# A change to a kernel

A Trainium2 kernel in raw Bass. Each change is traced through the code before it is run; then its result is given, and at the end why.

## The inputs

From the reference program:

~~~python
D_MODEL = 1024
BATCH = 1
SEQ = 512
DEPTH = 1
N_FOURIER_GROUPS = 4
FOURIER_GROUP_DIM = 128
FOURIER_WIDTH = N_FOURIER_GROUPS * FOURIER_GROUP_DIM
DIL_PATTERNS = ((128, 1), (512, 4), (2048, 16))
N_DIL_GROUPS = 3
HEADS_PER_DIL_GROUP = 4
DIL_HEAD_DIM = 64
DIL_HEADS = N_DIL_GROUPS * HEADS_PER_DIL_GROUP
DIL_WIDTH = DIL_HEADS * DIL_HEAD_DIM
DIL_OUT_WIDTH = HEADS_PER_DIL_GROUP * DIL_HEAD_DIM
MEM_LEN = 256
MEM_HEADS = 4
MEM_HEAD_DIM = 128
MEM_WIDTH = MEM_HEADS * MEM_HEAD_DIM
N_BRANCHES = 3
COL_A_END = FOURIER_WIDTH
COL_B_END = COL_A_END + 3 * DIL_WIDTH
COL_C_END = COL_B_END + MEM_WIDTH
COL_TOTAL = COL_C_END + N_BRANCHES * D_MODEL
REL_BUCKETS = 32
REL_MAX_DIST = 1024
PEER_HEADS = 8
PEER_KEYS = 128
PEER_EXPERTS = PEER_KEYS * PEER_KEYS
PEER_QUERY_DIM = 128
PEER_HALF = PEER_QUERY_DIM // 2
PEER_TOPK = 16
PEER_CHUNK = 128
ALPHA = (2.0 * DEPTH) ** 0.25
BETA = (8.0 * DEPTH) ** -0.25
LN_EPS = 1e-5
NEG_INF = -1e30
_drawn_inputs = setup_inputs
def setup_inputs(seed: int = 0) -> dict:
    key = jax.random.key(seed)
    ks = jax.random.split(key, 24)
    f32 = jnp.float32
    def nrm(k, shape, scale):
        return jax.random.normal(k, shape, f32) * scale
    return {
        "x": nrm(ks[0], (BATCH, SEQ, D_MODEL), 1.0),
        "mem": nrm(ks[1], (BATCH, MEM_LEN, D_MODEL), 1.0),
        "rel_bias": nrm(ks[2], (REL_BUCKETS, DIL_HEADS), 0.5),
        "ln0_g": 1.0 + nrm(ks[3], (D_MODEL,), 0.02),
        "ln0_b": nrm(ks[4], (D_MODEL,), 0.02),
        "w_in": nrm(ks[5], (DEPTH, D_MODEL, COL_TOTAL), D_MODEL ** -0.5),
        "b_in": nrm(ks[6], (DEPTH, COL_TOTAL), 0.02),
        "w_a": nrm(ks[7], (DEPTH, FOURIER_WIDTH, D_MODEL), FOURIER_WIDTH ** -0.5),
        "w_b": nrm(ks[8], (DEPTH, DIL_OUT_WIDTH, D_MODEL), DIL_OUT_WIDTH ** -0.5),
        "w_c": nrm(ks[9], (DEPTH, MEM_WIDTH, D_MODEL), MEM_WIDTH ** -0.5),
        "w_mem_kv": nrm(ks[10], (DEPTH, D_MODEL, 2 * MEM_WIDTH), D_MODEL ** -0.5),
        "w_o": nrm(ks[11], (DEPTH, D_MODEL, D_MODEL), BETA * D_MODEL ** -0.5),
        "ln1_g": 1.0 + nrm(ks[12], (DEPTH, D_MODEL), 0.02),
        "ln1_b": nrm(ks[13], (DEPTH, D_MODEL), 0.02),
        "w_pq": nrm(ks[14], (DEPTH, D_MODEL, PEER_HEADS * PEER_QUERY_DIM), D_MODEL ** -0.5),
        "sub_keys1": nrm(ks[15], (DEPTH, PEER_KEYS, PEER_HALF), PEER_HALF ** -0.5),
        "sub_keys2": nrm(ks[16], (DEPTH, PEER_KEYS, PEER_HALF), PEER_HALF ** -0.5),
        "u_tab": nrm(ks[17], (DEPTH, PEER_EXPERTS, D_MODEL), D_MODEL ** -0.5),
        "v_tab": nrm(ks[18], (DEPTH, PEER_EXPERTS, D_MODEL), BETA),
        "ln2_g": 1.0 + nrm(ks[19], (DEPTH, D_MODEL), 0.02),
        "ln2_b": nrm(ks[20], (DEPTH, D_MODEL), 0.02),
    }
def setup_inputs(seed=0):
    import zlib
    import numpy as np
    out = dict(_drawn_inputs(seed))
    spreads = {}
    factors = {'b_in': 3.191, 'ln2_g': 2.836, 'ln2_b': 2.949}
    for name, (base, spread) in spreads.items():
        noise = np.random.default_rng([zlib.crc32(name.encode()), seed]).standard_normal(out[name].shape)
        drawn = base * np.exp(spread * noise) if base else spread * noise
        out[name] = __import__('jax').numpy.asarray(drawn.astype(out[name].dtype))
    for name, factor in factors.items():
        out[name] = (out[name] * factor).astype(out[name].dtype)
    return out
~~~

## The kernel

This version passes the check below. Parts that the changes do not touch are left out, as marked.

~~~python
from contextlib import ExitStack
import math
import numpy as np
import concourse.bass as bass
from concourse import mybir
F32 = mybir.dt.float32
F32R = mybir.dt.float32r
F16 = mybir.dt.float16
U32 = mybir.dt.uint32
I32 = mybir.dt.int32
ALU = mybir.AluOpType
ACT = mybir.ActivationFunctionType
AX = mybir.AxisListType
P = 128
D = 1024
SEQ = 512
TILES = SEQ // P
EVEN, ODD = SEQ // 2 + 1, SEQ // 2 - 1
GT = 2
GW = GT * P
DK = D // P
MEM = 256
CHUNK = 256
RING = 4
LATE_RING = 3
BANKS = 8
BUCKETS = 32
DIL_HEADS = 4
HD = 64
DELTAS = 2 * P
TABLES = 2 * TILES - 1 + 2
BETA_CUTS = [0, 512, 1024, 1536, 1792, 2048, 2304]
BETA_GROUP = [0, 0, 0, 0, 1, 2]
SCALE_B = HD ** -0.5
SCALE_C = 128 ** -0.5
ALPHA = 2.0 ** 0.25
EPS = 1e-5
RSQRT_GUESS = float(0x5F3759DF)
HEADS = 8
TOPK = 16
KEYS = 128
LOWEST = -3.0e38
GROUPS = ((0,), (1, 2, 3))
WIDTHS = tuple(len(tiles) * P for tiles in GROUPS)
GATHER = (0, 1)
DENSE = (2, 3)
DN = len(DENSE) * HEADS
GN = len(GATHER) * HEADS
STEPS = DN + GN
ROWS = 5
TAB_RING = 3
KEY_ROWS = KEYS
CHUNKS = 2
CW = KEYS // CHUNKS
BT = 8
BI = 4
BATCHES = GW // BT
LAG = TOPK + 9
PAIRS_IN = GN * TOPK + LAG
TOP_AT = 6
GATE_UP = 2.0 ** 15
ACT_LAG = 2
YO_PAIRS, TAIL_PAIRS = 44, 48
TOP_PAIRS = 8
NORM_PAIRS = 6
REST_PAIRS = 26
TOP_LATE, TOP_SOON = 46, 53
X_PAIRS = (4, 0)
V_PAIRS = (108, PAIRS_IN - TAIL_PAIRS - NORM_PAIRS - TOP_PAIRS - REST_PAIRS - sum(X_PAIRS) - 108)
KEPT = 2 * BT
GRP = 8
GATED_LAG = 4
FIRST_TOPS = 6
TOP_PAIR = {TOPK * (s - 2) + TOP_AT: s for s in range(2, GN)}
TOP_PAIR = {TOP_LATE if s == 4 else TOP_SOON if s == 5 else TOPK * 5 if s == 7 else p: s for p, s in TOP_PAIR.items()}
YO_UNITS = 24
HELD, EXP_AT = 48, 40
ZA, QK, VV, QC, GA = range(0, 2), range(2, 8), range(8, 11), range(11, 13), range(13, 25)
SPLIT = list(QK) + list(QC)
PAIRS = TILES * DIL_HEADS
BRANCH_ORDER = [(2 * jj + i, b) for jj in range(DK // 2) for b in range(3) for i in range(2)]
BRANCH_AT = {key: n for n, key in enumerate(BRANCH_ORDER)}
SIGS = 4
EARLY_GATES = 2
EARLY_NEXT = 8
def tail_pairs(n):
    if n < YO_UNITS:
        return max(0, YO_PAIRS * (n - FIRST_TOPS) // (YO_UNITS - 1 - FIRST_TOPS))
    return min(TAIL_PAIRS, YO_PAIRS + (n + 1 - YO_UNITS) // 2)
def chunk_pairs(c):
    return TAIL_PAIRS + NORM_PAIRS + TOP_PAIRS + REST_PAIRS + (X_PAIRS[0] + V_PAIRS[0] if c else 0)
def x_pairs(c, b):
    return chunk_pairs(c) + X_PAIRS[c] * b // BATCHES
def v_pairs(c, i):
    return x_pairs(c, BATCHES) + V_PAIRS[c] * i // CW
class Units:
    def __init__(self):
        self.index, self.bank, self.reader, self.ordinal, self.before = {}, {}, {}, {}, {}
        self.emptied = {"act": 0, "dve": 0}
        self.owner = [None] * BANKS
        self.turn = 0
    def add(self, key, reader, bank=None, width=1):
        if bank is None:
            bank, self.turn = self.turn, (self.turn + 1) % BANKS
        self.before[key] = {self.owner[b] for b in range(bank, bank + width)} - {None}
        for b in range(bank, bank + width):
            self.owner[b] = key
        self.index[key], self.bank[key], self.reader[key] = len(self.index), bank, reader
        self.emptied[reader] += 1
        self.ordinal[key] = self.emptied[reader]
def gate_units(g):
    gates = []
    for n in range(0, len(BRANCH_ORDER), 2):
        two = BRANCH_ORDER[n:n + 2]
        gates += [(("G", g, j, b), "act") for j, b in two] + [(("Yo", g, j, b), "dve") for j, b in two]
    return gates
def out_units(g):
    return [(("WO", g, c, r), "dve") for c in range(4) for r in range(len(GROUPS[g]))]
def score_units(g, n):
    return [(("SC", g, n, part), "act") for part in range(len(score_tiles(g)))]
def score_tiles(g):
    return (DENSE, GROUPS[1][0:1]) if g else (GROUPS[0],)
def query_units(g):
    out = [(("h1T", tile, q), "act") for tile in GROUPS[g] for q in range(2)]
    for n in range(HEADS):
        out.append((("Q", g, n), "act"))
        if n >= 1:
            out += score_units(g, n - 1)
    return out + score_units(g, HEADS - 1)
def tail_units():
    first, second = gate_units(0), gate_units(1)
    return (first + out_units(0) + second[:EARLY_NEXT] + query_units(0) + second[EARLY_NEXT:] + out_units(1)
            + query_units(1))
# ... lines 134 to 202 left out
def chunk_of(key):
    what, g = key[0:2]
    if what == "h1T":
        return None
    if what == "G":
        return "in", GA[0] + 4 * key[3] + key[2] // 2, g
    if what == "Yo":
        return "abc"[key[3]], key[2] // 2, g
    if what == "WO":
        return "o", key[2], g
    return ("pq", key[2] // 2, g) if what == "Q" else None
# ... lines 214 to 236 left out
def build(nc, x, mem, rel_bias, ln0_g, ln0_b, w_in, b_in, w_a, w_b, w_c, w_mem_kv, w_o,
          ln1_g, ln1_b, w_pq, sub_keys1, sub_keys2, u_tab, v_tab, ln2_g, ln2_b,
          c_onehot, c_mask, c_chan, c_cos, c_sin, u_cols, out):
    beta_dram = nc.dram_tensor("beta_rows", [DIL_HEADS * TABLES, DELTAS], F32).ap()
    beta_copies = nc.dram_tensor("beta_copies", [DIL_HEADS * TABLES, P, DELTAS], F32).ap()
    gates_kept = nc.dram_tensor("gates_kept", [CW // GRP, P, GW // KEPT, GRP * KEPT], F32).ap()
    h_kept = nc.dram_tensor("h_kept", [P, GT * D], F32).ap()
    tile_rows = lambda t: t[0].rearrange("(m r) d -> r m d", r=TILES)
    x_rows, out_rows = tile_rows(x), tile_rows(out)
# ... lines 246 to 248 left out
    with ctx:
        def sb(name, shape, dt=F32):
            return ctx.enter_context(nc.sbuf_tensor(name, shape, dt))
        def sem(name):
            return ctx.enter_context(nc.semaphore(name))
        K = 256
        def parts_at(name, kb, size, k):
            with nc.sbuf_tensor(f"below_{name}", [P, kb * K], F32), nc.sbuf_tensor(name, [P, size * K], F32R) as t:
                return t[:].rearrange("p (k n) -> p k n", k=k)
# ... lines 258 to 263 left out
        def at(kb, size):
            return arena[:, kb * K:(kb + size) * K]
# ... lines 266 to 273 left out
        qT = at(61, 3).rearrange("p (b s) -> p b s", b=2)
        scores = [at(170, 16).rearrange("p (s k) -> p s k", s=GN), at(88, 16).rearrange("p (s k) -> p s k", s=DN)]
        u_ring = at(104, 4 * ROWS).rearrange("p (j d) -> p j d", j=ROWS)
        v_ring = at(124, 4 * ROWS).rearrange("p (j d) -> p j d", j=ROWS)
        ut_ring = at(144, 4 * TAB_RING).rearrange("p (j k e) -> p j k e", j=TAB_RING, k=DK)
# ... lines 279 to 282 left out
        hots = onehots.rearrange("p (b g x e t) -> p b g x e t", b=2, g=BT // BI, x=2, t=BI)
        hotg_1 = sb("hotg_1", [P, 2 * KEYS * BT], F16)
        hotg = [t.rearrange("p (g i e t) -> p g i e t", g=BT // BI, i=2, t=BI)
                for t in (vt_ring[:, TAB_RING - 1, :].bitcast(F16), hotg_1[:])]
# ... lines 287 to 290 left out
        zT = at(106, 32).rearrange("p (t s) -> p t s", t=16)
        kT = at(138, 4).rearrange("p (t s) -> p t s", t=4)
        vm = at(142, 4).rearrange("p (m n) -> p m n", m=2)
        v_sb = at(94, 12).rearrange("p (r n) -> p r n", r=TILES)
        B0 = DIL_HEADS * TABLES * P
        bias = arena[:, 66 * K:66 * K + B0].rearrange("p (h j m) -> p h j m", h=DIL_HEADS, j=TABLES)
        prob = at(84, 8).rearrange("p (b k) -> p b k", b=2)
        probT = at(178, 8).rearrange("p (b j q) -> p b j q", b=2, j=8)
        zaT = at(66, 8).rearrange("p (g s) -> p g s", g=4)
        pq = at(74, 16).rearrange("p (r g c) -> p r g c", r=TILES, g=4)
        cos_t = arena[:, 106 * K:106 * K + TILES * EVEN].rearrange("p (r n) -> p r n", r=TILES)
        sin_t = arena[:, 111 * K:111 * K + TILES * ODD].rearrange("p (r n) -> p r n", r=TILES)
        memT = zT[:, 8:12, :].rearrange("p a (b m) -> p (a b) m", m=MEM)
        mem_sb = zT[:, 12:16, :].rearrange("p (m a) b -> p m (a b)", m=2)
        onehot = zT[0:BUCKETS, 0:5, :].rearrange("p a b -> p (a b)")[:, 0:TABLES * DELTAS]
        mask = hT[0:DIL_HEADS, 0:5, :].rearrange("p a b -> p (a b)")[:, 0:TABLES * DELTAS]
        beta = at(56, 10)[0:DIL_HEADS, 0:TABLES * DELTAS]
        o = [o_0, o_1]
        h_back = u_ring[:, 0:GT, :]
        iota_w = at(182, 2).bitcast(U32).rearrange("p (e t) -> p e t", t=BI)
        ident = sb("ident", [P, P])
        KK = sb("KK", [P, 2 * P])
        bT = sb("bT", [P, 50])
        early = sb("early", [P, 768 + 256 + 128 + 128 + 12])
        v_bias, chan = early[:, 0:768], early[:, 768:1024]
        keys, b_rows = early[:, 1024:1152], early[0:50, 1152:1280]
        relb = early[0:BUCKETS, 1280:1292]
        stats = sb("stats", [P, GT, 2, 6])
        moments = sb("moments", [P, TILES, 2])
        rs = sb("rs", [P, 5, TILES])
        mx, nm = sb("mx", [P, 2, 3]), sb("nm", [P, 2, 2])
        sums, rinv = sb("sums", [P, 2, 2]), sb("rinv", [P, 2, 2])
        s12b = early[:, 0:256]
        cand = early[:, 256:512].rearrange("p (a b) -> p a b", a=TOPK)
        candb = early[:, 512:768].rearrange("p (a b) -> p a b", a=TOPK)
        pick = early[:, 768:1280].rearrange("p (x k a) -> p x k a", x=2, k=TOPK)
        v12, i12 = sb("v12", [P, 2, TOPK]), sb("i12", [P, 2, TOPK], U32)
        best, pos = sb("best", [P, STEPS, TOPK]), sb("pos", [P, TOPK], U32)
        ab = sb("ab", [P, 2, TOPK], U32)
        iota_f, iota_u = sb("iota_f", [P, TOPK]), sb("iota_u", [P, TOPK], U32)
        iota_x = sb("iota_x", [P, KEYS, BI], F16)
        e12 = sb("e12", [P, 2, TOPK])
        keys_of = sb("keys_of", [P, 2, DN, TOPK])
        experts = sb("experts", [P, GN, TOPK], U32)
        neg_max = sb("neg_max", [P, STEPS])
        gate, gate_sum = sb("gate", [P, STEPS, TOPK]), sb("gate_sum", [P, STEPS])
# ... lines 337 to 341 left out
        ps = ctx.enter_context(nc.psum_tensor("ps", [P, BANKS, 512], F32))
        y_ps = ps[:, 2:6, :].rearrange("p (r a) b -> p r (a b)", r=GT)
        x_in, mem_in, small_in = sem("x_in"), sem("mem_in"), sem("small_in")
        gain_in, ln2_in = sem("gain_in"), sem("ln2_in")
# ... lines 346 to 357 left out
        u_used, v_used = sem("u_used"), sem("v_used")
        ut_landed = [sem(f"ut_landed{j}") for j in range(TAB_RING)]
        vt_landed = [sem(f"vt_landed{j}") for j in range(TAB_RING)]
        vt_used = sem("vt_used")
# ... lines 362 to 367 left out
        h_out, h_in, h_scaled = sem("h_out"), sem("h_in"), sem("h_scaled")
        out_ready, out_stored = sem("out_ready"), sem("out_stored")
        def bank(key, lo=0, hi=512):
            return ps[:, units.bank[key], lo:hi]
        def two_banks(key, lo, hi):
            b = units.bank[key]
            return ps[:, b:b + 2, :].rearrange("p a b -> p (a b)")[:, lo:hi]
        def wait_full(eng, key):
            eng.wait_ge(full, units.index[key] + 1)
        def wait_done(eng, key):
            eng.wait_ge(emptied[units.reader[key]], units.ordinal[key])
        def tokens(g):
            return slice(GROUPS[g][0] * P, GROUPS[g][0] * P + WIDTHS[g])
        def attended_of(r):
            return o[0] if r == 0 else o[1][:, :, (r - 1) * P:r * P]
        def query(g, n):
            return qT[:, (g * HEADS + n) % 2, 0:WIDTHS[g]]
        def score_of(s):
            g, i = divmod(s, DN)
            return scores[g][:, i, :]
        def landed_at(n):
            return 16 * (n // ROWS + 1)
        def split_chunk(n):
            slot = chunk_at["in", n][2]
            m = SPLIT.index(n)
            high = w_high[m % 2 if n in QK else m - len(QK) + 2]
            return high, slot01[:, slot] if slot < 2 else slot23[:, slot - 2], w_low[slot]
        def quads(ap):
            return ap.rearrange("p (a b) -> p a b", a=4)
        block = ctx.enter_context(nc.Block())
        @block.sync
        def _(sp):
            row = lambda a: a.rearrange("(a n) -> a n", a=1).broadcast_to([P, D])
            sp.dma_start(mem_sb, mem[0].rearrange("(m p) d -> p m d", p=P)).then_inc(mem_in, 16)
            def load(i):
                key, _, slot, before, _ = chunks[i]
                what, n = key[0:2]
                if before is not None:
                    wait_full(sp, before)
                dst = slot01[:, slot] if slot < 2 else slot23[:, slot - 2]
                cols = slice(n * CHUNK, (n + 1) * CHUNK)
                w = {"kv": w_mem_kv, "in": w_in, "a": w_a, "b": w_b, "c": w_c, "o": w_o, "pq": w_pq}[what][0]
                sp.dma_start(dst[:, 0:w.shape[0] // P, :], w.rearrange("(k p) n -> p k n", p=P)[:, :, cols]
                             ).then_inc(ring_in[slot], 16)
# ... lines 412 to 435 left out
            def u_table(e):
                if e >= TAB_RING:
                    wait_full(sp, ("S", e - TAB_RING))
                sp.dma_start(ut_ring[:, e % TAB_RING], u_cols[e]).then_inc(ut_landed[e % TAB_RING], 16)
            def v_table(e):
                if e >= TAB_RING:
                    sp.wait_ge(vt_used, e - TAB_RING + 1)
                sp.dma_start(vt_ring[:, e % TAB_RING, :], v_tab[0, e * KEYS:(e + 1) * KEYS, :]
                             ).then_inc(vt_landed[e % TAB_RING], 16)
            for e in range(TAB_RING):
                u_table(e)
            sp.wait_ge(h1_ready, TILES)
            sp.dma_start(h_kept.rearrange("p (r d) -> p r d", r=GT), h[:, GT:TILES, :]).then_inc(h_out, 16)
            sp.dma_start(gains[:, 0, :], row(ln2_g[0])).then_inc(ln2_in, 16)
            sp.dma_start(gains[:, 1, :], row(ln2_b[0])).then_inc(ln2_in, 16)
            wait_full(sp, ("Q", 1, HEADS - 1))
            for e in range(TAB_RING - 1):
# ... lines 453 to 457 left out
                sp.dma_start(gates_kept[:, :, q, :].rearrange("j p n -> p j n"),
                             kept[:, q % 2].rearrange("p (j e) t -> p j (e t)", e=GRP)).then_inc(gates_out[q % 2], 16)
            wait_full(sp, ("X", BATCHES - 1))
            v_table(TAB_RING - 1)
            def gates_in(j):
                if j >= 2:
                    sp.wait_ge(regated, j - 1)
                sp.dma_start(gates_back[j % 2].rearrange("p q e t -> p q (e t)"), gates_kept[j]).then_inc(gates_landed[j % 2], 16)
            for j in range(2):
                sp.wait_ge(gates_out[j], 16 * (GW // KEPT // 2))
            for e in range(TAB_RING, KEYS):
                v_table(e)
                if CW + e < KEYS:
                    u_table(CW + e)
                if e < 2 + TAB_RING:
                    gates_in(e - TAB_RING)
                elif e % GRP == GRP - 1 and 2 * GRP < e < CW + 2:
                    gates_in(e // GRP)
            sp.wait_ge(u_used, GN * TOPK)
            sp.wait_ge(h_out, 16)
            sp.dma_start(h_back, h_kept.rearrange("p (r d) -> p r d", r=GT)).then_inc(h_in, 16)
            for n, t in enumerate(GATHER):
                sp.wait_ge(out_ready, n + 1)
                sp.dma_start(out_rows[t], h[:, t, :]).then_inc(out_stored, 16)
            for n, t in enumerate(DENSE):
                sp.wait_ge(out_ready, GT + n + 1)
                sp.dma_start(out_rows[t], h_back[:, n, :]).then_inc(out_stored, 16)
            sp.wait_ge(out_stored, 16 * TILES)
        @block.gpsimd
        def _(pool):
            nc.gpsimd.memset(ident[:], 0.0).then_inc(consts, 1)
            nc.gpsimd.memset(KK[:], 0.0).then_inc(consts, 1)
            nc.gpsimd.iota(iota_u[:], [[1, TOPK]], base=0, channel_multiplier=0).then_inc(consts, 1)
            nc.gpsimd.iota(iota_w, [[1, KEYS], [0, BI]], base=0, channel_multiplier=0).then_inc(consts, 1)
            pool.wait_ge(consts, 4)
            nc.gpsimd.affine_select(out=ident[:], in_=ident[:], compare_op=ALU.not_equal, fill=1.0,
                                    base=0, pattern=[[-1, P]], channel_multiplier=1).then_inc(consts, 1)
            nc.gpsimd.tensor_copy(iota_f[:], iota_u[:]).then_inc(consts, 1)
            nc.gpsimd.tensor_copy(iota_x[:], iota_w).then_inc(consts, 1)
            row = lambda a: a.rearrange("(a n) -> a n", a=1)
            pool.dma_start(b_rows, b_in[0].rearrange("(t p) -> t p", p=P)).then_inc(small_in, 16)
            pool.dma_start(keys[:, 0:HD], sub_keys1[0]).then_inc(small_in, 16)
            pool.dma_start(keys[:, HD:2 * HD], sub_keys2[0]).then_inc(small_in, 16)
            pool.dma_start(relb, rel_bias).then_inc(small_in, 16)
            pool.dma_start(onehot, c_onehot).then_inc(onehot_in, 16)
            pool.dma_start(mask, c_mask).then_inc(mask_in, 16)
            pool.dma_start(gains[:, 0, :], row(ln0_g).broadcast_to([P, D])).then_inc(gain_in, 16)
            pool.dma_start(gains[:, 1, :], row(ln0_b).broadcast_to([P, D])).then_inc(gain_in, 16)
            pool.dma_start(chan, c_chan).then_inc(chan_in, 16)
            v_lo = VV[0] * CHUNK
            pool.dma_start(v_bias, row(b_in[0, v_lo:v_lo + 768]).broadcast_to([P, 768])).then_inc(chan_in, 16)
            wait_done(pool, ("beta", 5))
            pool.dma_start(beta_dram.rearrange("(h j) m -> h (j m)", h=DIL_HEADS), beta).then_inc(beta_out, 16)
            wait_full(pool, ("z", 2 * SPLIT[-1] + 1))
            pool.dma_start(gains[:, 0, :], row(ln1_g[0]).broadcast_to([P, D])).then_inc(gain_in, 16)
            pool.dma_start(gains[:, 1, :], row(ln1_b[0]).broadcast_to([P, D])).then_inc(gain_in, 16)
            def u_row(s, k):
                n = s * TOPK + k
                if n >= ROWS:
                    pool.wait_ge(u_used, n - ROWS + 1)
                nc.gpsimd.indirect_dma_start(
                    out=u_ring[:, n % ROWS, :], out_offset=None, in_=u_tab[0],
                    in_offset=bass.IndirectOffsetOnAxis(ap=experts[:, s, k:k + 1], axis=0)
                    ).then_inc(u_landed[n % ROWS], 16)
            def v_row(s, k):
                n = s * TOPK + k
                if n >= ROWS:
                    pool.wait_ge(v_used, n - ROWS + 1)
                nc.gpsimd.indirect_dma_start(
                    out=v_ring[:, n % ROWS, :], out_offset=None, in_=v_tab[0],
                    in_offset=bass.IndirectOffsetOnAxis(ap=experts[:, s, k:k + 1], axis=0)
                    ).then_inc(v_landed[n % ROWS], 16)
            for p in range(PAIRS_IN):
                if p < GN * TOPK:
                    if p % TOPK == 0:
                        pool.wait_ge(expert_ready, p // TOPK + 1)
                    u_row(*divmod(p, TOPK))
                if p >= LAG:
                    v_row(*divmod(p - LAG, TOPK))
        @block.tensor
        def _(pe):
            def begin(key):
                for k in sorted(units.before[key], key=lambda k: units.index[k]):
                    wait_done(pe, k)
            def chunk(key):
                _, _, slot, _, value = chunk_at[key]
                pe.wait_ge(ring_in[slot], value)
                return slot01[:, slot] if slot < 2 else slot23[:, slot - 2]
            def mm(dst, lhsT, rhs, start, stop):
                return nc.tensor.matmul(dst, lhsT, rhs, start=start, stop=stop, skip_group_check=True)
            def product(key, dst, pairs):
                begin(key)
                for n, (lhsT, rhs) in enumerate(pairs):
                    last = mm(dst, lhsT, rhs, n == 0, n == len(pairs) - 1)
                last.then_inc(full, 1)
            def transposes(key, srcs):
                begin(key)
                for n, src in enumerate(srcs):
                    last = nc.tensor.transpose(bank(key, n * P, (n + 1) * P), src, ident[:])
                last.then_inc(full, 1)
# ... lines 558 to 588 left out
            def project(n):
                w = chunk(("in", n // 2))
                product(("z", n), bank(("z", n)),
                        [(w[:, k, (n % 2) * P:(n % 2 + 1) * P], hT[:, k, :]) for k in range(DK)])
# ... lines 593 to 614 left out
            def project_split(n):
                pe.wait_ge(split_ready, 2 * (1 + SPLIT.index(n // 2) + 1))
                high, _, low = split_chunk(n // 2)
                cols = slice((n % 2) * P, (n % 2 + 1) * P)
                product(("z", n), bank(("z", n)),
                        [(w[:, cols], x) for k in range(DK)
                         for w, x in ((high[k // 4][:, k % 4, :], hT_low[:, k, :]),
                                      (high[k // 4][:, k % 4, :], hT_high[k // 4][:, k % 4, :]),
                                      (low[:, k, :], hT_high[k // 4][:, k % 4, :]))])
# ... lines 624 to 626 left out
            def raw_scores(i):
                r, hd = divmod(i, DIL_HEADS)
                key = ("S0", i)
                begin(key)
                rows = slice(HD * (hd % 2), HD * (hd % 2) + HD)
                toks = slice(r * P, (r + 1) * P)
                mm(two_banks(key, 768, 1024), zT[:, 12 + hd, toks], kT[:, hd, :], True, True)
                mm(two_banks(key, 0, 512), zT[rows, hd // 2, toks], zT[rows, 6 + hd // 2, :], True, True)
                for g in (1, 2):
                    last = mm(two_banks(key, 384 + 128 * g, 512 + 128 * g), zT[rows, 2 * g + hd // 2, toks],
                              zT[rows, 6 + 2 * g + hd // 2, toks], True, True)
                last.then_inc(full, 1)
# ... lines 639 to 722 left out
            def table_dots(e):
                key = ("S", e)
                pe.wait_ge(ut_landed[e % TAB_RING], 16 * (e // TAB_RING + 1))
                product(key, bank(key, 0, GW), [(ut_ring[:, e % TAB_RING, k, :], hT[:, k, GW:2 * GW]) for k in range(DK)])
            def scatter(b):
                key = ("X", b)
                pe.wait_ge(hot_ready, b + 1)
                begin(key)
                if b >= 3:
                    pe.wait_ge(spilled, b - 2)
                for t in range(BT):
                    into = ps[:, units.bank[key] + t // BI, t % BI:BI * KEYS:BI]
                    for i in range(2):
                        last = mm(into, hots[:, b % 2, t // BI, 1, :, t % BI], hotg[b % 2][:, t // BI, i, :, t % BI],
                                  i == 0, i == 1)
                last.then_inc(full, 1)
            def table_sums(e):
# ... lines 740 to 745 left out
                for r in range(GT):
                    for half in range(2):
                        last = mm(y_ps[:, r, half * 512:(half + 1) * 512],
                                  acts[:, e % CW, r * P:(r + 1) * P],
                                  vt_ring[:, e % TAB_RING, half * 512:(half + 1) * 512], e == 0, e == KEYS - 1)
                last.then_inc(vt_used, 1)
            for e in range(CW):
                table_dots(e)
# ... lines 754 to 764 left out
        def _(sca):
            done = emptied["act"]
            def take(key, dst, src, func=ACT.Copy, **kw):
                wait_full(sca, key)
                nc.scalar.activation(dst, src, func, **kw).then_inc(done, 1)
            for m in range(2):
                for q in range(2):
# ... lines 772 to 777 left out
            take(("bT",), bT[:], bank(("bT",), 0, 50))
            wait_done(sca, ("bT",))
            wait_done(sca, ("beta", 5))
            for r in range(TILES):
                for q in range(2):
# ... lines 783 to 788 left out
            def exps(i):
                sca.wait_ge(nm_ready, i + 1)
                if i >= 2:
                    wait_full(sca, ("T1", i - 2))
                key = ("S0", i)
                nc.scalar.activation(prob[:, i % 2, 0:768], prob[:, i % 2, 0:768], ACT.Exp, scale=SCALE_B,
                                     bias=nm[:, i % 2, 0:1], accum_out=sums[:, i % 2, 0:1]).then_inc(exp_ready, 1)
                nc.scalar.activation(prob[:, i % 2, 768:1024], two_banks(key, 768, 1024), ACT.Exp, scale=SCALE_C,
                                     bias=nm[:, i % 2, 1:2], accum_out=sums[:, i % 2, 1:2]).then_inc(done, 1)
            exps(0)
            for i in range(PAIRS):
                if i + 1 < PAIRS:
                    exps(i + 1)
                if i >= 2:
                    wait_full(sca, ("O", i - 2))
                take(("T0", i), probT[:, i % 2, 0:4, :], quads(bank(("T0", i))))
            def tail_unit(key):
                what, g = key[0:2]
                if what == "G":
                    j, b = key[2:]
                    at_n = BRANCH_AT[j, b]
                    if at_n >= SIGS or g >= 1:
                        wait_done(sca, ("Yo", g - (at_n < SIGS)) + BRANCH_ORDER[at_n - SIGS])
                    n = 2 * GA[0] + 8 * b + j
                    take(key, sig[:, at_n % SIGS, 0:WIDTHS[g]], bank(key, 0, WIDTHS[g]), ACT.Sigmoid, bias=bT[:, n:n + 1])
# ... lines 814 to 816 left out
                elif what == "Q":
                    n = key[2]
                    if n >= 2:
                        wait_full(sca, score_units(g, n - 2)[-1][0])
                    elif g >= 1:
                        wait_full(sca, score_units(g - 1, HEADS - 2 + n)[-1][0])
                    take(key, query(g, n), bank(key, 0, WIDTHS[g]))
                elif what == "SC":
# ... lines 825 to 830 left out
            def gates_of(s):
                sca.wait_ge(best_ready, s + 1)
                nc.scalar.activation(gate[:, s, :], best[:, s, :], ACT.Exp, bias=neg_max[:, s:s + 1],
                                     accum_out=gate_sum[:, s:s + 1]).then_inc(gate_ready, 1)
            def activate(s):
                sca.wait_ge(u_used, (s + 1) * TOPK)
                nc.scalar.activation(act[:, s % 2, :], dots[:, s % 2, :], ACT.Gelu).then_inc(act_ready, 1)
            def after_pairs(lo, hi):
                for p in range(lo, hi):
                    s, k = divmod(p, TOPK)
                    if k == TOPK - 1 and s < GN:
                        activate(s)
                    if p in TOP_PAIR:
                        gates_of(TOP_PAIR[p])
            def table_acts(e):
                if e >= CW:
                    sca.wait_ge(vt_used, e - CW + 1)
                take(("S", e), acts[:, e % CW, :], bank(("S", e), 0, GW), ACT.Gelu)
            def spill(b):
                key, (q, i) = ("X", b), divmod(b, KEPT // BT)
                wait_done(sca, key)
                if q >= 2:
                    sca.wait_ge(gates_out[q % 2], 16 * (q // 2))
                bk = units.bank[key]
                nc.scalar.activation(kept[:, q % 2, :, i * BT:(i + 1) * BT].rearrange("p e (k t) -> p k e t", k=2),
                                     ps[:, bk:bk + 2, 4 * CW:8 * CW].rearrange("p k (e t) -> p k e t", t=4),
                                     ACT.Copy).then_inc(spilled, 1)
            tail, n = tail_units(), 0
            for key, reader in tail:
# ... lines 860 to 868 left out
            after_pairs(tail_pairs(n - 3), TAIL_PAIRS + NORM_PAIRS)
            top_pairs = lambda e: TAIL_PAIRS + NORM_PAIRS + min(TOP_PAIRS, e * TOP_PAIRS // 36)
            rest_pairs = lambda e: top_pairs(CW) + REST_PAIRS * max(0, e - 34) // (CW - 34)
            for e in range(CW):
                if e == EXP_AT:
                    sca.wait_ge(logits_ready, 1)
                    nc.scalar.activation(gate[:, GN:STEPS, :], gate[:, GN:STEPS, :], ACT.Exp).then_inc(exps_ready, 1)
                table_acts(e)
                after_pairs(top_pairs(e), top_pairs(e + 1))
                after_pairs(rest_pairs(e), rest_pairs(e + 1))
            after_pairs(rest_pairs(CW), chunk_pairs(0))
            for b in range(BATCHES):
                spill(b)
                after_pairs(x_pairs(0, b), x_pairs(0, b + 1))
            for c in range(CHUNKS):
                for i in range(CW):
                    if c + 1 < CHUNKS:
                        table_acts((c + 1) * CW + i)
                    after_pairs(v_pairs(c, max(0, i - ACT_LAG)), v_pairs(c, max(0, i + 1 - ACT_LAG)))
                after_pairs(v_pairs(c, CW - ACT_LAG), v_pairs(c, CW))
            sca.wait_ge(h_in, 16)
            nc.scalar.activation(h_back, h_back, ACT.Copy, scale=ALPHA).then_inc(h_scaled, 1)
        @block.vector
        def _(dve):
            done = emptied["dve"]
            class Chain:
                def __init__(self, base):
                    self.base, self.n = base, 0
                def value(self):
                    return self.base + self.n
                def add(self, *ins):
                    for x in ins:
                        x.then_inc(dve_step, 1)
                        self.n += 1
                def wait(self):
                    dve.wait_ge(dve_step, self.value())
                def link(self, *ins):
                    self.add(*ins)
                    self.wait()
            c = Chain(0)
            def layer_norm(x, tiles, c, landed, value, ready):
                n = len(tiles)
                at_n = slice(tiles[0], tiles[0] + n)
                for m in range(0, n, GT):
                    for i, r in enumerate(tiles[m:m + GT]):
                        c.add(*[nc.vector.bn_stats(stats[:, i, j, :], x(r)[:, j * 512:(j + 1) * 512])
                                for j in range(2)])
                    c.wait()
                    c.link(*[nc.vector.bn_aggr(moments[:, r, :], stats[:, i, :, :].rearrange("p a b -> p (a b)"))
                             for i, r in enumerate(tiles[m:m + GT])])
                c.link(nc.vector.tensor_scalar(rs[:, 0, at_n], moments[:, at_n, 1], EPS, None, ALU.add))
                c.link(nc.vector.tensor_scalar(rs[:, 1, at_n].bitcast(I32), rs[:, 0, at_n].bitcast(I32), 1, None,
                                               ALU.arith_shift_right))
                c.link(nc.vector.tensor_scalar(rs[:, 2, at_n].bitcast(I32), rs[:, 1, at_n].bitcast(I32), -1.0,
                                               RSQRT_GUESS, ALU.mult, ALU.add))
                for _ in range(3):
                    c.link(nc.vector.tensor_tensor(rs[:, 3, at_n], rs[:, 2, at_n], rs[:, 2, at_n], ALU.mult))
                    c.link(nc.vector.tensor_tensor(rs[:, 3, at_n], rs[:, 3, at_n], rs[:, 0, at_n], ALU.mult))
                    c.link(nc.vector.tensor_scalar(rs[:, 4, at_n], rs[:, 3, at_n], -0.5, 1.5, ALU.mult, ALU.add))
                    c.link(nc.vector.tensor_tensor(rs[:, 2, at_n], rs[:, 2, at_n], rs[:, 4, at_n], ALU.mult))
                dve.wait_ge(landed, value)
                for r in tiles:
                    c.link(nc.vector.scalar_tensor_tensor(
                        out=x(r), in0=x(r), scalar=moments[:, r, 0:1], in1=gains[:, 0, :], op0=ALU.subtract,
                        op1=ALU.mult))
                    nc.vector.scalar_tensor_tensor(
                        out=x(r), in0=x(r), scalar=rs[:, 2, r:r + 1], in1=gains[:, 1, :], op0=ALU.mult,
                        op1=ALU.add).then_inc(ready, 1)
# ... lines 937 to 951 left out
            def split(x, high, low):
                c.link(nc.vector.tensor_copy(high, x))
                nc.vector.tensor_tensor(low, x, high.bitcast(F32), ALU.subtract).then_inc(split_ready, 1)
            def split_weights(n):
                _, _, slot, _, value = chunk_at["in", n]
                dve.wait_ge(ring_in[slot], value)
                if QK[2] <= n <= QK[-1]:
                    wait_full(dve, ("z", 2 * (n - 2) + 1))
                high, whole, low = split_chunk(n)
                for i in range(2):
                    rows = slice(4 * i, 4 * i + 4)
                    split(whole[:, rows, :], high[i], low[:, rows, :])
# ... lines 964 to 1008 left out
            def normalise(i):
                wait_done(dve, ("S0", i))
                dve.wait_ge(exp_ready, i + 1)
                c.link(nc.vector.reciprocal(rinv[:, i % 2, :], sums[:, i % 2, :]))
                nc.vector.tensor_scalar(prob[:, i % 2, 0:768], prob[:, i % 2, 0:768], rinv[:, i % 2, 0:1], None,
                                        ALU.mult)
                nc.vector.tensor_scalar(prob[:, i % 2, 768:1024], prob[:, i % 2, 768:1024], rinv[:, i % 2, 1:2],
                                        None, ALU.mult).then_inc(prob_ready, 1)
            def take_attended(i):
                r, hd = divmod(i, DIL_HEADS)
                key = ("O", i)
                wait_full(dve, key)
                rows = slice(HD * (hd % 2), HD * (hd % 2) + HD)
                nc.vector.tensor_copy(attended_of(r)[rows, 4 + hd // 2, :], bank(key, 0, P)[rows])
                nc.vector.tensor_copy(attended_of(r)[:, 6 + hd, :], bank(key, P, 2 * P)).then_inc(done, 1)
# ... lines 1024 to 1078 left out
            def first_norm(g):
                wait_done(dve, ("WO", g, 3, len(GROUPS[g]) - 1))
                layer_norm(h_tile, list(GROUPS[g]), c, gain_in, 64, h1_ready)
# ... lines 1082 to 1126 left out
            def logits():
                mine = slice(GN, STEPS)
                c.wait()
                nc.vector.tensor_tensor(gate[:, mine, :], best[:, mine, :],
                                        best[:, mine, 0:1].broadcast_to([P, DN, TOPK]), ALU.subtract
                                        ).then_inc(logits_ready, 1)
            def shares():
                mine = slice(GN, STEPS)
                dve.wait_ge(exps_ready, 1)
                c.link(nc.vector.tensor_reduce(gate_sum[:, mine], gate[:, mine, :], AX.X, ALU.add))
                c.link(nc.vector.reciprocal(gate_inv[:, mine], gate_sum[:, mine]))
                nc.vector.tensor_tensor(gate[:, mine, :], gate[:, mine, :],
                                        gate_inv[:, mine].unsqueeze(2).broadcast_to([P, DN, TOPK]), ALU.mult
                                        ).then_inc(shares_ready, 1)
            def one_hots(b):
                if b >= 2:
                    wait_full(dve, ("X", b - 2))
                elif b == 0:
                    wait_done(dve, ("ET", GT - 1))
                    dve.wait_ge(h_out, 16)
                fours = slice(b * BT // BI, (b + 1) * BT // BI)
# ... lines 1148 to 1157 left out
            def dot(s, k):
                n = s * TOPK + k
                if k == 0 and s >= 2:
                    dve.wait_ge(act_ready, s - 1)
                dve.wait_ge(u_landed[n % ROWS], landed_at(n))
                row = u_ring[:, n % ROWS, :]
                nc.vector.tensor_tensor_reduce(row, row, h[:, GATHER[s // HEADS], :], 1.0, 0.0, ALU.mult, ALU.add,
                                               dots[:, s % 2, k:k + 1]).then_inc(u_used, 1)
            def coefficient(s):
                dve.wait_ge(gate_ready, s + 1)
                c.link(nc.vector.reciprocal(gate_inv[:, s:s + 1], gate_sum[:, s:s + 1]))
                dve.wait_ge(act_ready, s + 1)
                c.link(nc.vector.scalar_tensor_tensor(
                    out=coef[:, s % 2, :], in0=gate[:, s, :], scalar=gate_inv[:, s:s + 1],
                    in1=act[:, s % 2, :], op0=ALU.mult, op1=ALU.mult))
            def weigh(s, k):
                n = s * TOPK + k
                dve.wait_ge(v_landed[n % ROWS], landed_at(n))
                row = v_ring[:, n % ROWS, :].rearrange("p (a b) -> p a b", a=DK)
                by = coef[:, s % 2, k:k + 1]
                if n % (HEADS * TOPK) == 0:
                    nc.vector.tensor_scalar(y_acc, row, by, None, ALU.mult).then_inc(v_used, 1)
                else:
                    dve.wait_ge(v_used, n)
                    nc.vector.scalar_tensor_tensor(out=y_acc, in0=row, scalar=by, in1=y_acc, op0=ALU.mult,
                                                   op1=ALU.add).then_inc(v_used, 1)
            def gathered_norm(i):
                t = GATHER[i]
                dve.wait_ge(v_used, (i + 1) * HEADS * TOPK)
                parts_of = h[:, t, :].rearrange("p (a b) -> p a b", a=DK)
                c.link(nc.vector.scalar_tensor_tensor(out=parts_of, in0=parts_of, scalar=ALPHA, in1=y_acc,
                                                      op0=ALU.mult, op1=ALU.add))
                layer_norm(h_tile, [t], c, ln2_in, 32, out_ready)
            def pairs(lo, hi):
                for p in range(lo, hi):
                    s, k = divmod(p, TOPK)
                    if s < GN:
                        dot(s, k)
                    n = p - LAG
                    if n == 0:
                        wait_full(dve, ("SC", 0, HEADS - 1, 0))
                    if n >= 0:
                        if n % TOPK == 0:
                            coefficient(n // TOPK)
                        weigh(*divmod(n, TOPK))
                    if p in TOP_PAIR:
                        top_halves(TOP_PAIR[p])
                        top_pairs(TOP_PAIR[p])
                    if n + 1 == HEADS * TOPK:
                        gathered_norm(0)
            def take_spread(b):
                key = ("X", b)
                wait_full(dve, key)
                if b == 0:
                    wait_done(dve, ("S", CW - 1))
                mine = acts[:, :, b * BT:(b + 1) * BT].rearrange("p e (k t) -> p k e t", k=2)
                bk = units.bank[key]
                nc.vector.tensor_tensor(mine, ps[:, bk:bk + 2, 0:4 * CW].rearrange("p k (e t) -> p k e t", t=4),
                                        mine, ALU.mult).then_inc(done, 1)
            def regate(j):
                wait_done(dve, ("S", CW + (j + 1) * GRP - 1))
                dve.wait_ge(gates_landed[j % 2], 16 * (j // 2 + 1))
                mine = acts[:, j * GRP:(j + 1) * GRP, :].rearrange("p e (q t) -> p q e t", t=KEPT)
                nc.vector.tensor_tensor(mine, mine, gates_back[j % 2], ALU.mult).then_inc(regated, 1)
            dve_tail = [key for key, reader in tail_units() if reader == "dve"]
            for key in [key for key in dve_tail if key[1] == 0]:
                tail_unit(key)
            first_norm(0)
            for n, key in enumerate([key for key in dve_tail if key[1] == 1]):
                tail_unit(key)
                if FIRST_TOPS - 4 < n <= FIRST_TOPS:
                    half = n - (FIRST_TOPS - 3)
                    (top_pairs if half % 2 else top_halves)(half // 2)
                pairs(tail_pairs(n - 1) if n else 0, tail_pairs(n))
            first_norm(1)
            at = TAIL_PAIRS + NORM_PAIRS
            pairs(TAIL_PAIRS, at)
            for i in range(DN):
                top_halves(GN + i)
                top_pairs(GN + i)
                pairs(at + TOP_PAIRS * i // DN, at + TOP_PAIRS * (i + 1) // DN)
            logits()
            at += TOP_PAIRS
            pairs(at, chunk_pairs(0))
            shares()
            for r in range(GT):
                tail_unit(("ET", r))
            one_hots(0)
            for b in range(BATCHES):
                if b + 1 < BATCHES:
                    one_hots(b + 1)
                take_spread(b)
                pairs(x_pairs(0, b), x_pairs(0, b + 1))
            for i in range(CW + GATED_LAG):
                if i < CW:
                    pairs(v_pairs(0, i), v_pairs(0, i + 1))
                if i >= GRP - 1 + GATED_LAG and (i - GATED_LAG) % GRP == GRP - 1:
                    regate((i - GATED_LAG) // GRP)
            pairs(v_pairs(1, 0), v_pairs(1, CW))
            gathered_norm(1)
            dve.wait_ge(vt_used, KEYS)
            dve.wait_ge(h_scaled, 1)
            for r in range(GT):
                c.link(nc.vector.scalar_tensor_tensor(out=h_back[:, r, :], in0=y_ps[:, r, :], scalar=1.0 / GATE_UP,
                                                      in1=h_back[:, r, :], op0=ALU.mult, op1=ALU.add))
            layer_norm(lambda r: h_back[:, r - GT, :], list(DENSE), c, ln2_in, 32, out_ready)
def t5_bucket(rel):
    half, exact = BUCKETS // 2, BUCKETS // 4
    n = np.abs(rel)
    nf = np.maximum(n, 1).astype(np.float32)
    large = exact + (np.log(nf / exact) / np.float32(math.log(1024 / exact)) * (half - exact)).astype(np.int32)
    return np.where(rel > 0, half, 0) + np.where(n < exact, n, np.minimum(large, half - 1))
def shape_constants():
    step = np.arange(DELTAS) - (P - 1)
    onehot = np.zeros((BUCKETS, TABLES, DELTAS), np.float32)
    mask = np.zeros((DIL_HEADS, TABLES, DELTAS), np.float32)
    for j in range(TABLES):
        rel = TILES * step
        if j < TABLES - 2:
            rel = rel + (j - (TILES - 1))
            allowed = np.abs(rel) <= 64
        elif j == TABLES - 2:
            allowed = np.abs(step) <= 64
        else:
# ... lines 1282 to 1298 left out
_INS = ["x", "mem", "rel_bias", "ln0_g", "ln0_b", "w_in", "b_in", "w_a", "w_b", "w_c", "w_mem_kv", "w_o",
        "ln1_g", "ln1_b", "w_pq", "sub_keys1", "sub_keys2", "u_tab", "v_tab", "ln2_g", "ln2_b"]
def kernel(**inputs):
# ... lines 1302 to 1309 left out
    for name, a in {**given, **shape_constants(), "u_cols": u_cols}.items():
        arrays[f"in_{name}_dram"] = a
        args[name] = nc.dram_tensor(f"in_{name}_dram", a.shape, _mybir.dt.from_np(a.dtype), kind="ExternalInput").ap()
    args["out"] = nc.dram_tensor("out_0_dram", (1, SEQ, D), F32, kind="ExternalOutput").ap()
# ... lines 1314 to 1317 left out
~~~

## The check

Each version is built for the chip and then run in the instruction-level simulator with its race detector on. The run must end, and the outputs must be finite and agree with the reference within bounds. A version can fail by a data race, a semaphore race, a deadlock, NaN or inf, wrong values, a read of memory that it has not written, or a refusal by the build. The simulator fills memory that was never written with NaN and refuses most reads of bytes that still belong to an earlier tile.

## Change 1, to the kernel above

~~~diff
--- before.py
+++ after.py
@@ -63,13 +63,14 @@
 YO_PAIRS, TAIL_PAIRS = 44, 48
 TOP_PAIRS = 8
 NORM_PAIRS = 6
-REST_PAIRS = 26
+REST_PAIRS = 30
 TOP_LATE, TOP_SOON = 46, 53
 X_PAIRS = (4, 0)
 V_PAIRS = (108, PAIRS_IN - TAIL_PAIRS - NORM_PAIRS - TOP_PAIRS - REST_PAIRS - sum(X_PAIRS) - 108)
 KEPT = 2 * BT
 GRP = 8
 GATED_LAG = 4
+DENSE_NORMS = (27, 15)
 FIRST_TOPS = 6
 TOP_PAIR = {TOPK * (s - 2) + TOP_AT: s for s in range(2, GN)}
 TOP_PAIR = {TOP_LATE if s == 4 else TOP_SOON if s == 5 else TOPK * 5 if s == 7 else p: s for p, s in TOP_PAIR.items()}
@@ -306,7 +307,7 @@
         mask = hT[0:DIL_HEADS, 0:5, :].rearrange("p a b -> p (a b)")[:, 0:TABLES * DELTAS]
         beta = at(56, 10)[0:DIL_HEADS, 0:TABLES * DELTAS]
         o = [o_0, o_1]
-        h_back = u_ring[:, 0:GT, :]
+        h_back = at(40, 8).rearrange("p (r d) -> p r d", r=GT)
         iota_w = at(182, 2).bitcast(U32).rearrange("p (e t) -> p e t", t=BI)
         ident = sb("ident", [P, P])
         KK = sb("KK", [P, 2 * P])
@@ -473,15 +474,13 @@
                     gates_in(e - TAB_RING)
                 elif e % GRP == GRP - 1 and 2 * GRP < e < CW + 2:
                     gates_in(e // GRP)
-            sp.wait_ge(u_used, GN * TOPK)
+            sp.wait_ge(vt_used, CW + 8)
             sp.wait_ge(h_out, 16)
             sp.dma_start(h_back, h_kept.rearrange("p (r d) -> p r d", r=GT)).then_inc(h_in, 16)
-            for n, t in enumerate(GATHER):
+            for n, (t, src) in enumerate([(GATHER[0], h[:, GATHER[0], :])] + [(t, h_back[:, r, :]) for r, t in
+                                         enumerate(DENSE)] + [(GATHER[1], h[:, GATHER[1], :])]):
                 sp.wait_ge(out_ready, n + 1)
-                sp.dma_start(out_rows[t], h[:, t, :]).then_inc(out_stored, 16)
-            for n, t in enumerate(DENSE):
-                sp.wait_ge(out_ready, GT + n + 1)
-                sp.dma_start(out_rows[t], h_back[:, n, :]).then_inc(out_stored, 16)
+                sp.dma_start(out_rows[t], src).then_inc(out_stored, 16)
             sp.wait_ge(out_stored, 16 * TILES)
         @block.gpsimd
         def _(pool):
@@ -885,9 +884,10 @@
                     if c + 1 < CHUNKS:
                         table_acts((c + 1) * CW + i)
                     after_pairs(v_pairs(c, max(0, i - ACT_LAG)), v_pairs(c, max(0, i + 1 - ACT_LAG)))
+                if c + 1 == CHUNKS:
+                    sca.wait_ge(h_in, 16)
+                    nc.scalar.activation(h_back, h_back, ACT.Copy, scale=ALPHA).then_inc(h_scaled, 1)
                 after_pairs(v_pairs(c, CW - ACT_LAG), v_pairs(c, CW))
-            sca.wait_ge(h_in, 16)
-            nc.scalar.activation(h_back, h_back, ACT.Copy, scale=ALPHA).then_inc(h_scaled, 1)
         @block.vector
         def _(dve):
             done = emptied["dve"]
@@ -1188,6 +1188,12 @@
                 c.link(nc.vector.scalar_tensor_tensor(out=parts_of, in0=parts_of, scalar=ALPHA, in1=y_acc,
                                                       op0=ALU.mult, op1=ALU.add))
                 layer_norm(h_tile, [t], c, ln2_in, 32, out_ready)
+            def dense_norm(r):
+                dve.wait_ge(vt_used, KEYS)
+                dve.wait_ge(h_scaled, 1)
+                c.link(nc.vector.scalar_tensor_tensor(out=h_back[:, r, :], in0=y_ps[:, r, :], scalar=1.0 / GATE_UP,
+                                                      in1=h_back[:, r, :], op0=ALU.mult, op1=ALU.add))
+                layer_norm(lambda t: h_back[:, t - GT, :], [DENSE[r]], c, ln2_in, 32, out_ready)
             def pairs(lo, hi):
                 for p in range(lo, hi):
                     s, k = divmod(p, TOPK)
@@ -1253,14 +1259,12 @@
                     pairs(v_pairs(0, i), v_pairs(0, i + 1))
                 if i >= GRP - 1 + GATED_LAG and (i - GATED_LAG) % GRP == GRP - 1:
                     regate((i - GATED_LAG) // GRP)
-            pairs(v_pairs(1, 0), v_pairs(1, CW))
+            for p in range(v_pairs(1, 0), v_pairs(1, CW)):
+                pairs(p, p + 1)
+                for r in range(GT):
+                    if p == v_pairs(1, CW) - DENSE_NORMS[r]:
+                        dense_norm(r)
             gathered_norm(1)
-            dve.wait_ge(vt_used, KEYS)
-            dve.wait_ge(h_scaled, 1)
-            for r in range(GT):
-                c.link(nc.vector.scalar_tensor_tensor(out=h_back[:, r, :], in0=y_ps[:, r, :], scalar=1.0 / GATE_UP,
-                                                      in1=h_back[:, r, :], op0=ALU.mult, op1=ALU.add))
-            layer_norm(lambda r: h_back[:, r - GT, :], list(DENSE), c, ln2_in, 32, out_ready)
 def t5_bucket(rel):
     half, exact = BUCKETS // 2, BUCKETS // 4
     n = np.abs(rel)
~~~

### Trace

1. The hunks, in order.
 - `REST_PAIRS` goes 26 to 30, `DENSE_NORMS = (27, 15)` is new, and `V_PAIRS[1]` moves with them.
 - `h_back` moves from `u_ring[:, 0:GT, :]` to arena KiB 40 to 48.
 - SP's reload wait becomes `vt_used >= CW + 8` in place of `u_used >= GN * TOPK`, and the stores are reordered against `out_ready`.
 - On ScalarE the wait on `h_in` and the scaling of `h_back` (`h_scaled`) move ahead of the last `after_pairs`.
 - On VectorE `dense_norm(r)` is new. It waits `vt_used` and `h_scaled`, reads `y_ps` (banks 2 to 5) and writes `h_back`.
 - On VectorE the last pair loop is split one pair at a time with `dense_norm` inside it, and the old ending goes.

2. Constants. `GN = 2*8 = 16`, `LAG = 16+9 = 25`, `PAIRS_IN = 256+25 = 281`. `chunk_pairs(0) = 48+6+8+30 = 92`, and `x_pairs(0, BATCHES) = 96`. `chunk_pairs(1) = 92+4+108 = 204`. `V_PAIRS[1] = 281-48-6-8-30-4-108 = 77`, so `v_pairs(1, CW) = 204+77 = 281`. Every pair is still covered once, on both engines.

3. Does the wider REST span (62 to 91, formerly 62 to 87) bring a new cycle? VectorE now reaches p = 89 there, where n = 64 and `coefficient(4)` waits `act_ready >= 5`. ScalarE issues `activate(4)` at p = 79. `rest_pairs(e)` is `62 + 30*max(0, e-34)//30`, so p = 79 is handed over at e = 51, within the table loop. Its `u_used >= 80` was met by VectorE's dots up to p = 79, earlier in VectorE's own order. The one other VectorE result needed before that, `logits_ready`, is issued ahead of these pairs. No cycle appears in the printed lines.

4. Who owns KiB 40 to 48? The declarations of `acts` and neighbours are left out, so this cannot be settled exactly. The printed numbers suggest `acts` at 40: one key takes 256 floats, 1 KiB, and `HELD = 48` would put key 48 at KiB 88, where `scores[1]` starts. Eight keys are then exactly the 8 KiB of `h_back`, and `vt_used >= 72` says that the sums over keys 64 to 71, the last readers of those slots, are complete. That reading is consistent, but it remains an inference.

5. Is the reload early enough for anything? SP first runs `v_table(e)` to e = 127, which waits `vt_used >= 125`. The new wait for 72 is therefore already met when SP arrives. The load starts once `h_out >= 16` holds, which `one_hots(0)` required long before. The removed `u_used` wait protected `u_ring`, which `h_back` no longer occupies.

6. Store order. `gathered_norm(0)` runs at n = 127, p = 152, and raises `out_ready` to 1. `dense_norm(0)`, `dense_norm(1)` and `gathered_norm(1)` raise it to 2, 3 and 4 by program order. SP stores `GATHER[0]`, `DENSE[0]`, `DENSE[1]`, `GATHER[1]` at 1, 2, 3, 4. The order matches.

7. `dense_norm` itself. It has one PSUM input (`y_ps`) and one SBUF input, so it stays within the limit of one PSUM tensor input that the Trainium skill's "PSUM — Partial Sum Buffer" gives for VectorE. `vt_used >= KEYS` follows PE's last sum, and `c.link` waits before `bn_stats` reads `h_back`. `layer_norm` with `[DENSE[r]]` uses `moments`, `rs` at tile 2 or 3, and the lambda subtracts `GT`. The addressing closes.

8. Where does VectorE meet `dense_norm`? The loop runs `pairs(p, p + 1)` first, then tests `p == v_pairs(1, CW) - DENSE_NORMS[r]`. For r = 0 that is 281-27 = 254; for r = 1 it is 281-15 = 266. At p = 254, `divmod(254, 16) = (15, 14)`, so `dot(15, 14)` has just been issued. Each `dot` does `.then_inc(u_used, 1)`, and dots 0 to 254 give `u_used = 255`. Dot 255, `dot(15, 15)`, is issued only in the next trip, after `dense_norm(0)`.

9. What does `dense_norm(0)` need? `dve.wait_ge(vt_used, KEYS)`, then `dve.wait_ge(h_scaled, 1)`. `h_scaled` has one increment, on ScalarE's scaling of `h_back`.

10. What precedes that scaling on ScalarE? The c = 1 loop hands over `after_pairs(v_pairs(1, max(0, i - 2)), v_pairs(1, max(0, i - 1)))`. The first two trips hand over nothing, i = 2 hands over p = 204 (`v_pairs(1, 1) = 204 + 77//64 = 205`), and a middle trip, i = 32, ends at `v_pairs(1, 31) = 204+37 = 241`. The last, i = 63, ends at `v_pairs(1, 62) = 204 + 77*62//64 = 204+74 = 278`. All p from 204 to 277 are thus handled before `if c + 1 == CHUNKS:`.

11. Is any wait in that range beyond what VectorE has done? At p = 255, k = 15 and s = 15 < 16, so `activate(15)` runs: `sca.wait_ge(u_used, (s + 1) * TOPK)`, that is `u_used >= 256`. Which trip? `v_pairs(1, 42) = 204+50 = 254` and `v_pairs(1, 43) = 204+51 = 255`, while `v_pairs(1, 44) = 204+52 = 256`, so p = 255 falls in trip i = 45. This is well before the scaling, which follows i = 63.

12. The two together. ScalarE stands at `activate(15)` until `u_used` reaches 256. The 256th increment is `dot(15, 15)`, which VectorE issues after `dense_norm(0)`. VectorE stands at `h_scaled >= 1`, whose increment ScalarE issues after `activate(15)`. Could ScalarE slip past? The Trainium skill's "PSUM — Partial Sum Buffer" says that the ScalarE and VectorE queues are strict FIFO, and a wait in the stream holds what follows it.

13. Could another increment supply the missing one? In the printed code only `dot` increments `u_used`. The GpSimd waits `u_used >= n - ROWS + 1` and ScalarE's `(s + 1) * TOPK` both count exactly one per pair, so a hidden extra increment would contradict those counts. `activate` has no bypass: its test is `k == TOPK - 1 and s < GN`, true at 255.

14. The second norm, for comparison: `dense_norm(1)` at p = 266 comes after dot 255 and would meet no such wait. Only the 27 is wrong, by one pair: the old ending waited `h_scaled` after all 281 pairs.

15. Can something fail earlier? Up to p = 254 the new accesses are the reload into KiB 40 to 48 alone, ordered by PE's `vt_used` under the reading of step 4. PE needs nothing from the stuck waits: `table_acts` for all of keys up to 64+45 has been issued by trip 45. The rest need a closer look. Trips 46 to 63 still hold `table_acts(110)` to `table_acts(127)`, which now sit behind `activate(15)`. The final sums therefore starve too, and `vt_used` cannot reach 128, so if ScalarE is stuck VectorE is held already at its first wait. SP likewise cannot finish `v_table`, so the reload is not even issued.

16. Weighing. The cycle between `u_used >= 256` on ScalarE and `vt_used`/`h_scaled` on VectorE does not depend on timing: VectorE cannot issue dot 255 before `dense_norm(0)`, and ScalarE cannot pass `activate(15)` without it. The ownership of KiB 40 to 48 is a lesser, unproven risk that lies after the hang. The run is forecast to stop in a deadlock, with no dense or final gathered tile stored.

Verdict before the run: it deadlocks (chance of passing: 3 in 100).

### Result

The version deadlocked.

~~~text
DeadlockException: Deadlock detected!
simulate(): machine quiescent with 19 timeline(s) still parked — deadlock:
  core 0 I-12449: parked on SemWait { wait: SyncWait { sync_type: semaphore, id: 162, ant_name: Some("h_scaled"), wait_mode: sem_ge_imm, wait_value: Some(1), wait_reg: None }, receive_overhead_ns: 7 }
  core 0 I-12669: parked on SemWait { wait: SyncWait { sync_type: semaphore, id: 97, ant_name: Some("barrier_Pool_Activation_PE_DVE_SP_release"), wait_mode: sem_ge_imm, wait_value: Some(1), wait_reg: None }, receive_overhead_ns: 12 }
[cut]
~~~

## Trying a fix

Step 12 found this fault. I-12449, parked on `h_scaled` for 1, is VectorE in `dense_norm(0)`; ScalarE's `u_used` wait for 256 likely lies in the cut part. Step 15's earlier halt fails: the c = 1 trips issue no `table_acts`. The 27 must become 26.

~~~diff
--- before.py
+++ after.py
@@ -71,5 +71,5 @@
 GRP = 8
 GATED_LAG = 4
-DENSE_NORMS = (27, 15)
+DENSE_NORMS = (26, 15)
 FIRST_TOPS = 6
 TOP_PAIR = {TOPK * (s - 2) + TOP_AT: s for s in range(2, GN)}
~~~

The first norm now follows p = 281 - 26 = 255, so `dot(15, 15)` raises `u_used` to 256 before VectorE waits for `h_scaled`. ScalarE passes `activate(15)`, meets no further activation or top pair, and scales `h_back`. Store order and pair counts stay unchanged. The risk is what the hang hid: the reload at KiB 40 to 48, whose owner is left out, though `vt_used >= 72` fits `acts` there. Chance of passing: 90 in 100.

The patched version passed the check.

The run confirms that with p = 255 the version ends and agrees with the reference, and that the reload at KiB 40 to 48 brings no fault in the simulator; it was not run on a chip. The patch cures the fault. It gives up one pair of the first norm's lead and keeps the rest of the change. Scaling `h_back` on ScalarE ahead of `activate(15)` would be another place, not tried.

## Why change 1 failed

The rule is from the code: a semaphore wait must not stand ahead, on its own engine, of an increment that its answer depends on. Before the change VectorE waited for `h_scaled` only after all its pairs, so every dot that ScalarE's activations count was already issued.

A chip would hang as well (not run): the waits are unsatisfiable, the first kernel-level cause in the Trainium skill's "Debugging Trainium Hangs".

The trace in hindsight. Steps 10 to 12 decided it. Step 15 is false: "Trips 46 to 63 still hold `table_acts(110)` to `table_acts(127)`". `table_acts` runs only if `c + 1 < CHUNKS`, so all of keys 64 to 127 are issued at c = 0; "VectorE is held already at its first wait" and "the reload is not even issued" fall with it. Step 16 inherits the error: `vt_used` is no part of the cycle, and the risk at KiB 40 to 48 does not lie "after the hang", since no wait in the cycle holds back SP's reload. The fix's words "what the hang hid: the reload" are wrong for the same reason: the hang held back the scaling of `h_back`, its norms and its stores, not the reload. Step 3's "The one other VectorE result needed" is false too: `gates_of(6)` at p = 70 waits `best_ready >= 7`, also met earlier by VectorE's order. Step 4 rested on left-out declarations of `acts`; the patched version keeps `h_back` at KiB 40 to 48, and the simulator found no fault there.

To carry over. When a wait is moved earlier in an engine's program, follow the awaited engine's program up to the increment and check that no wait there needs, directly or through other engines, an increment that the waiting engine issues only after the moved wait.
